# A change to a kernel

A Trainium2 kernel in Tile. Each change is traced through the code before it is run; then its result is given, and at the end why.

## The inputs

From the reference program:

~~~python
D_MODEL = 2048
BATCH = 1
SEQ = 256
DEPTH = 2
SGU_CHUNK = 128
SGU_GROUPS = 8
SGU_HEAD = 128
SGU_WIDTH = SGU_GROUPS * SGU_HEAD
MLA_HEADS = 8
MLA_Q_RANK = 512
MLA_KV_RANK = 512
MLA_NOPE = 128
MLA_ROPE = 64
MLA_V = 128
ROPE_THETA = 10000.0
ATTN_BLOCK = 128
HYB_IN = 2 * SGU_WIDTH + MLA_Q_RANK + MLA_KV_RANK + MLA_ROPE
HYB_MIX = SGU_WIDTH + MLA_HEADS * MLA_V
SSM_INNER = 2 * D_MODEL
SSM_HEAD_DIM = 64
SSM_HEADS = SSM_INNER // SSM_HEAD_DIM
SSM_GROUPS = 8
SSM_STATE = 128
SSM_CONV = 5
SSM_CHUNK = 256
SSM_CONV_CH = SSM_INNER + 2 * SSM_GROUPS * SSM_STATE
SSM_IN = SSM_INNER + SSM_CONV_CH + 2 * SSM_HEADS
FFN_HIDDEN = 4 * D_MODEL
N_EVEN = (DEPTH + 1) // 2
N_ODD = DEPTH // 2
EPS = 1e-6
kernel_name = 'hybrid_gmlp_mla_mamba2_adaln_encoder'
_first_inputs = setup_inputs
~~~

The reference program's inputs, by name, type and shape:

~~~text
x: float32 [1, 256, 2048]
c: float32 [1, 2048]
positions: int32 [1, 256]
ada_w: float32 [2, 2048, 12288]
ada_b: float32 [2, 12288]
norm_mix_g: float32 [2, 2048]
norm_ffn_g: float32 [2, 2048]
ffn_w1: float32 [2, 2048, 8192]
ffn_w2: float32 [2, 8192, 2048]
hyb_w_in: float32 [1, 2048, 3136]
sgu_norm_g: float32 [1, 1024]
sgu_w: float32 [1, 8, 128, 128]
sgu_b: float32 [1, 8, 128]
mla_q_norm_g: float32 [1, 512]
mla_kv_norm_g: float32 [1, 512]
mla_w_uq: float32 [1, 512, 1536]
mla_w_ukv: float32 [1, 512, 2048]
hyb_w_out: float32 [1, 2048, 2048]
ssm_w_in: float32 [1, 2048, 10368]
ssm_conv_w: float32 [1, 5, 6144]
ssm_conv_b: float32 [1, 6144]
ssm_dt_bias: float32 [1, 2, 64]
ssm_a_log: float32 [1, 2, 64]
ssm_d: float32 [1, 64]
ssm_norm_g: float32 [1, 4096]
ssm_w_out: float32 [1, 4096, 2048]
final_norm_g: float32 [2048]
~~~

## The kernel

This version passes the check below. Parts that the changes do not touch are left out, as marked.

~~~python
import math
from contextlib import ExitStack
import concourse.bass as bass
import concourse.tile as tile
from concourse import mybir
from concourse._compat import with_exitstack
F32 = mybir.dt.float32
F32R = mybir.dt.float32r
I32 = mybir.dt.int32
AF = mybir.ActivationFunctionType
ALU = mybir.AluOpType
AX = mybir.AxisListType
P = 128
S = 256
D = 2048
HALF = D // 2
KT = D // P
EPS = 1e-6
HEADS = 8
SCALE = (128 + 64) ** -0.5
GELU_C = math.sqrt(2.0 / math.pi)
PC = {}
# ... lines 23 to 30 left out
NPRM = _o
CC = {"ident": (0, 128), "rot": (128, 256), "invf": (256, 257), "tf": (257, 769), "tb": (769, 1281)}
NCST = 1281
SH1, SC1, G1, SH2, SC2, G2 = range(6)
ON_PE = (0, G1)
BY_TILE = ((0, SC1), (0, SH1), *((l, j) for l in range(2) for j in (SC2, SH2, G2)))
# ... lines 37 to 56 left out
):
    nc = tc.nc
    keep = ctx.enter_context(tc.tile_pool(name="keep", bufs=1))
    acts = {"A": ctx.enter_context(tc.tile_pool(name="actA", bufs=16))}
    wp = ctx.enter_context(tc.tile_pool(name="wp", bufs=3))
    ev = ctx.enter_context(tc.tile_pool(name="ev", bufs=9))
    pso = ctx.enter_context(tc.tile_pool(name="pso", bufs=4, space=bass.MemoryType.PSUM))
    ps1 = ctx.enter_context(tc.tile_pool(name="ps1", bufs=1, space=bass.MemoryType.PSUM))
    psm = ctx.enter_context(tc.tile_pool(name="psm", bufs=3, space=bass.MemoryType.PSUM))
    dram = ctx.enter_context(tc.tile_pool(name="dram", bufs=1, space=bass.MemoryType.DRAM))
    def sc(dt=F32):
        return ev.tile([P, S], dt, name="s")
    def bank():
        return psm.tile([P, 2 * S], F32, name="m")
    def pair():
        return acts["B"].tile([P, 2, S], F32, name="B")
    def flat(a):
        return a.rearrange("p a t -> p (a t)")
    cT = keep.tile([P, KT], F32, name="cT")
    nc.sync.dma_start(cT, cT_d)
    cst = keep.tile([P, 257], F32, name="cst")
# ... lines 78 to 81 left out
    x = keep.tile([P, KT, S], F32, name="x")
    for i in range(4):
        nc.sync.dma_start(x[:, 4 * i:4 * i + 4, :], xT[:, 4 * i:4 * i + 4, :])
    prm = keep.tile([P, NPRM], F32, name="prm")
# ... lines 86 to 90 left out
    def pr(name, i=None, n=1):
        a, b = PC[name]
        return prm[:, a:b] if i is None else prm[:, a + i:a + i + n]
    avg = {}
    for n in (D, 512):
        avg[n] = keep.tile([P, P], F32, name=f"avg{n}")
        nc.vector.memset(avg[n], 1.0 / n)
    epsc = keep.tile([P, 2], F32, name="epsc")
# ... lines 99 to 101 left out
    nc.scalar.activation(condT := keep.tile([P, KT], F32, name="condT"), cT, AF.Tanh, scale=0.5)
    nc.vector.scalar_tensor_tensor(condT, condT, 1.0, cT, op0=ALU.add, op1=ALU.mult)
    nc.vector.tensor_scalar(condT, condT, 0.5, None, op0=ALU.mult)
    def spread_cond(pool):
        cond = pool.tile([P, D], F32, name="cond")
        nc.gpsimd.dma_start(cond, cr_d[0].partition_broadcast(P))
        for i in range(4):
            v = cond[:, i * 512:(i + 1) * 512]
            pc = bank()
            nc.scalar.activation(pc, v, AF.Tanh, scale=0.5)
            nc.vector.scalar_tensor_tensor(v, pc, 1.0, v, op0=ALU.add, op1=ALU.mult)
        return cond
# ... lines 114 to 118 left out
    def more(*pools):
        for name, r in rings.items():
            r[1:] = [(wp, 3)] + [(pool, n[name]) for pool, n in pools if n.get(name)]
        stream["look"] = sum(n for _, n in rings["whi"][1:]) - 1
    def slot(name, width, dt=F32):
        i, pools = rings[name][0], rings[name][1:]
        rings[name][0] += 1
        i %= sum(n for _, n in pools)
        for pool, n in pools:
            if i < n:
                return pool.tile([P, width], dt, name=name, bufs=n)
            i -= n
    more()
    def load(src):
        raw = slot("raw", D)
        nc.sync.dma_start(raw, src)
        return raw
# ... lines 136 to 149 left out
    def chunk():
        stream["used"] += 1
        return 2 * stream["used"] - 2
    def cut(w, a, n):
        st = stream
        i = w + a // HALF
        while len(st["halves"]) <= i + st["look"] and (st["cur"] or st["next"] < len(st["src"])):
            next_half()
        hi, lo = st["halves"][i]
        a %= HALF
        return hi[:, a:a + n], lo[:, a:a + n]
    def mm(o, w, s, act, first, last, clear=True):
        hi, lo = cut(w, s * P, P)
        if o.shape[-1] == S:
            for n, (a, b) in enumerate(((hi, 0), (hi, 1), (lo, 0))):
                nc.tensor.matmul(
                    o, a, act[:, b, :], start=clear and first and n == 0, stop=last and n == 2,
                    skip_group_check=True,
                )
            return
        nc.tensor.matmul(o, hi, flat(act), start=first, stop=False, skip_group_check=True)
        nc.tensor.matmul(o[:, :S], lo, act[:, 0, :], start=False, stop=last, skip_group_check=True)
    def acc_tile():
        return pso.tile([P, 2 * S], F32, name="o")
    def spare_bank():
        return ps1.tile([P, 2 * S], F32, name="p1")
    def gemm(hl, single=False):
        o = acc_tile()
        if single:
            o = o[:, :S]
        n = len(hl)
        for k in range(n):
            if k % KT == 0:
                w = chunk()
            mm(o, w, k % KT, hl[k], k == 0, k == n - 1)
        return o
    def gemm4(hl, n=None, spare=True, feed=None, hook=None, single=False):
        os = [spare_bank() if spare and m == 0 else acc_tile() for m in range(4)]
        if single:
            os = [o[:, :S] for o in os]
        n = n or len(hl)
        for k in range(n):
            if feed is not None:
                feed(k)
            if k % 4 == 0:
                w = chunk()
            for m in range(4):
                mm(os[m], w, (k % 4) * 4 + m, hl[k], k == 0, k == n - 1)
            if hook is not None:
                hook(k)
        return os
    def gemm16(hl, feed):
        banks = [spare_bank()] + [acc_tile() for _ in range(4)] + [bank() for _ in range(3)]
        os = [b[:, i * S:(i + 1) * S] for b in banks for i in range(2)]
        for k in range(KT):
            feed(k)
            w = chunk()
            for m in range(16):
                mm(os[m], w, m, hl[k], k == 0, k == KT - 1, m % 2 == 0)
        return os
    def total(o, bias=None, scale=None, out=None):
        if o.shape[-1] == S:
            r = sc() if out is None else out
            if bias is not None:
                nc.scalar.activation(r, o, AF.Identity, bias=bias)
            elif scale is not None:
                nc.scalar.activation(r, o, AF.Copy, scale=scale)
            else:
                nc.scalar.copy(r, o)
            return r
        b = sc()
        if bias is not None:
            nc.scalar.activation(b, o[:, S:], AF.Identity, bias=bias)
        elif scale is not None:
            nc.scalar.activation(b, o[:, S:], AF.Copy, scale=scale)
        else:
            nc.scalar.copy(b, o[:, S:])
        r = sc() if out is None else out
        if scale is not None:
            nc.vector.scalar_tensor_tensor(r, o[:, :S], scale, b, op0=ALU.mult, op1=ALU.add)
        else:
            nc.vector.tensor_tensor(r, o[:, :S], b, op=ALU.add)
        return r
    def split_into(hl, a):
        nc.scalar.copy(hl[:, 0, :], a)
        nc.vector.tensor_tensor(hl[:, 1, :], a, hl[:, 0, :].bitcast(F32), op=ALU.subtract)
        return hl
    def split(a, tag, pool=None):
        return split_into((pool or acts[tag]).tile([P, 2, S], F32R, name=tag), a)
    mod = {(l, j): keep.tile([P, KT], F32, name=f"mod{l}{j}") for l in range(2) for j in range(6)}
# ... lines 240 to 268 left out
    def ada_sum(l, j, t, raw):
        m = mod[l, j]
        ins = nc.vector.scalar_tensor_tensor(
            raw, raw, 0.5, state["cond"], op0=ALU.mult, op1=ALU.mult, accum_out=m[:, t:t + 1]
        )
        if state["pin"]:
            state["pin"] -= 1
            tc.keep_in_program_order(ins)
        if t == KT - 1 and (l, j) not in BY_TILE:
            t0 = KT // 2 if (l, j) == ON_PE else 0
            nc.vector.tensor_tensor(m[:, t0:], m[:, t0:], pr("adab", (l * 6 + j) * KT + t0, KT - t0), op=ALU.add)
    def ada_queue(js, over, skip=0):
        state["todo"] += js
        state["rate"] = len(state["todo"]) / over
        state["due"] = -skip * state["rate"]
    def ada_units():
        state["due"] += state["rate"]
        while state["due"] >= 1.0 and state["todo"]:
            state["due"] -= 1.0
            ada_unit(*state["todo"].pop(0))
    def ada_held():
        held, state["hold"] = state["hold"] or [], None
        for u in held:
            ada_sum(*u)
    def ada_flush():
        while state["todo"]:
            ada_unit(*state["todo"].pop(0))
    def units(*js):
        return [(l, j, t) for l, j in js for t in range(KT)]
    def gains(l, name, j):
        g = keep.tile([P, KT], F32, name=f"gs{l}{name}")
        nc.vector.scalar_tensor_tensor(g, mod[l, j], 1.0, pr(name), op0=ALU.add, op1=ALU.mult)
        return g
    def sumsq(a, acc, first):
        if first:
            nc.scalar.activation(acc, a, AF.Square)
            return
        sq = sc()
        nc.scalar.activation(sq, a, AF.Square)
        nc.vector.tensor_tensor(acc, acc, sq, op=ALU.add)
    def tables():
        tc.keep_in_program_order(nc.scalar.preload_act_table_set("natural_log_exp_and_others"))
    def rsqrts(rs, vs, eps):
        for r, v in zip(rs, vs):
            nc.scalar.activation(r, v, AF.Ln, bias=eps)
        for r in rs:
            nc.scalar.activation(r, r, AF.Exp, scale=-0.5)
        for r, v in zip(rs, vs):
            t = sc()[:, :r.shape[-1]]
            nc.vector.scalar_tensor_tensor(t, v, eps, r, op0=ALU.add, op1=ALU.mult)
            nc.vector.scalar_tensor_tensor(t, t, -0.5, r, op0=ALU.mult, op1=ALU.mult)
            nc.vector.scalar_tensor_tensor(r, t, 1.5, r, op0=ALU.add, op1=ALU.mult)
    def colmean(parts, n):
        ms = bank()[:, :S]
        for i, a in enumerate(parts):
            nc.tensor.matmul(ms, avg[n], a, start=i == 0, stop=i == len(parts) - 1, skip_group_check=True)
        return ms
    def rms(parts, n):
        r = ev.tile([P, S], F32, name="rstd", bufs=1)
        rsqrts([r], [colmean(parts, n)], eps1)
        return r
    def xstats():
        return keep.tile([P, 2, S], F32, name="xacc", tag="xacc", bufs=1)
    def xstat(acc, t):
        if t == KT - 1:
            tc.keep_in_program_order(nc.vector.tensor_tensor(acc[:, 1, :], x[:, t, :], x[:, t, :], op=ALU.mult))
        else:
            sumsq(x[:, t, :], acc[:, 0, :], t == 0)
    def h_tile(t, r, gs, sh, fast=False):
        n = sc()
        nc.vector.tensor_tensor(n, x[:, t, :], r, op=ALU.mult)
        h = acts["A"].tile([P, 2, S], F32R, name="A")
        if fast:
            nc.scalar.activation(h[:, 0, :], n, AF.Identity, bias=sh, scale=gs)
            nc.vector.tensor_scalar(n, n, gs, sh, op0=ALU.mult, op1=ALU.add)
            nc.vector.tensor_tensor(h[:, 1, :], n, h[:, 0, :].bitcast(F32), op=ALU.subtract)
            return h
        nc.scalar.activation(n, n, AF.Identity, bias=sh, scale=gs)
        return split_into(h, n)
    def feeder(acc, cols):
        r = rms([acc[:, 0, :], acc[:, 1, :]], D)
        state["pin"] = 3
        hl = []
        def feed(k):
            if k == 1:
                ada_held()
            while len(hl) < min(k + 4, KT):
                t = len(hl)
                hl.append(h_tile(t, r, *cols(t), t < 2))
        return hl, feed
    def need(l, j, t):
        if (l, j, t) in state["todo"]:
            state["todo"].remove((l, j, t))
            ada_unit(l, j, t)
    def bias(l, j, t):
        i = (l * 6 + j) * KT + t
        return pr("adab")[:, i:i + 1]
    def by_tile(l, name, jc, jh, t):
        need(l, jc, t)
        need(l, jh, t)
        gs, sh = mod[l, jc][:, t:t + 1], mod[l, jh][:, t:t + 1]
        nc.vector.scalar_tensor_tensor(gs, gs, bias(l, jc, t), pr(name, t), op0=ALU.add, op1=ALU.mult)
        nc.vector.tensor_tensor(sh, sh, bias(l, jh, t), op=ALU.add)
        return gs, sh
    def columns(gs, sh):
        return lambda t: (gs[:, t:t + 1], sh[:, t:t + 1])
    def add_x(t, o, g):
        for i in range(o.shape[-1] // S):
            nc.vector.scalar_tensor_tensor(
                x[:, t, :], o[:, i * S:(i + 1) * S], g[:, t:t + 1], x[:, t, :], op0=ALU.mult, op1=ALU.add
            )
    def ffn(l, hl, feed, acc, rest, over, then=None, extra=(), done=lambda: None):
        g2 = mod[l, G2]
        with ExitStack() as es:
            fp = es.enter_context(tc.tile_pool(name="fp", bufs=1))
            b2 = None
            more(*extra, (fp, dict(raw=1, whi=1, wlo=1)))
            for half in range(2):
                hid = []
                def f1(o):
                    t = total(o)
                    nc.vector.scalar_tensor_tensor(t, t, 0.0, t, op0=ALU.max, op1=ALU.mult)
                    hid.append(split(t, "B") if len(hid) < 16 else split(t, "B2", b2))
                os = []
                if half == 0:
                    os = gemm16(hl, feed)
                    done()
                    more((fp, dict(raw=1, whi=1, wlo=1)))
                    b2 = es.enter_context(tc.tile_pool(name="b2", reuse_waits="tile", bufs=16))
                    ada_queue(units((l, G2)) + rest, over)
                for o in os:
                    f1(o)
                for m in range(len(os), 32):
                    f1(gemm(hl))
                for m in range(KT):
                    if half == 0:
                        need(l, G2, m)
                        nc.vector.tensor_tensor(g2[:, m:m + 1], g2[:, m:m + 1], bias(l, G2, m), op=ALU.add)
                    if half == 1 and m == KT - 1:
                        tables()
                        more()
                    add_x(m, gemm(hid, half == 1 and m == KT - 1), g2)
                    if half == 1:
                        xstat(acc, m)
                        if then is not None:
                            then(m)
    def rotary(cos, sin, pi_):
        ang = sc()
        k = sc()
        nc.vector.tensor_copy(ang, pi_)
        nc.vector.tensor_scalar(ang, ang, invf, None, op0=ALU.mult)
        magic = 1.5 * 2.0 ** 23
        nc.vector.tensor_scalar(k, ang, 1.0 / (2.0 * math.pi), magic, op0=ALU.mult, op1=ALU.add)
        nc.vector.tensor_scalar(k, k, magic, None, op0=ALU.subtract)
        rest, e = 2.0 * math.pi, 5
        for i in range(4):
            part = math.floor(rest * 2.0 ** e) / 2.0 ** e if i < 3 else rest
            nc.vector.scalar_tensor_tensor(ang, k, -part, ang, op0=ALU.mult, op1=ALU.add)
            rest -= part
            e += 8
        lim = 3.1415925
        nc.vector.tensor_scalar(k, ang, lim, -lim, op0=ALU.min, op1=ALU.max)
        nc.scalar.activation(sin, k, AF.Sin)
        nc.vector.tensor_scalar(ang, ang, math.pi / 2, None, op0=ALU.add)
        nc.vector.tensor_scalar(k, ang, math.pi, None, op0=ALU.is_gt)
        nc.vector.scalar_tensor_tensor(ang, k, -2.0 * math.pi, ang, op0=ALU.mult, op1=ALU.add)
        nc.vector.tensor_scalar(k, ang, lim, -lim, op0=ALU.min, op1=ALU.max)
        nc.scalar.activation(cos, k, AF.Sin)
    def start(cos, sin, first, pool):
        with tc.tile_pool(name="sp", reuse_waits="tile", bufs=1) as sp:
            more((pool, dict(raw=3)), (sp, dict(raw=4)))
            pairs = []
            for i in range(8):
                sq = sp.tile([P, 2, S], F32, name="sq", bufs=3) if i else sp.tile([P, 2, S], F32, name="sq0")
# ... lines 443 to 448 left out
            def feed(k):
                while len(hl) < min(k + 2, KT):
                    t = len(hl)
                    gs, sh = by_tile(0, "mix0", SC1, SH1, t)
                    n = sp.tile([P, S], F32, name="h32", bufs=4)
                    nc.vector.tensor_tensor(n, x[:, t, :], r, op=ALU.mult)
                    nc.scalar.activation(n, n, AF.Identity, bias=sh, scale=gs)
                    h32.append(n)
                    hl.append(split(n, "A"))
            pi_ = sp.tile([P, S], I32, name="pi", bufs=1)
# ... lines 459 to 461 left out
            for kt in range(KT):
                feed(kt)
                if kt == 4:
                    rotary(cos, sin, pi_)
# ... lines 466 to 470 left out
                for ch in range(2):
                    for tt in range(2):
                        nc.tensor.matmul(
                            ov[tt][ch], h32[kt][:, tt * P:(tt + 1) * P], w[:, ch * 512:(ch + 1) * 512],
                            start=kt == 0, stop=kt == KT - 1, skip_group_check=True,
                        )
                if kt == KT - 1:
# ... lines 478 to 480 left out
                for m in range(8):
                    nc.tensor.matmul(
                        oq[m], w[:, (8 + m) * P:(9 + m) * P], h32[kt],
                        start=kt == 0 and m % 2 == 0, stop=kt == KT - 1, skip_group_check=True,
                    )
        return hl, ov, oq
    def hybrid(acc, pool):
        cos = pool.tile([P, S], F32, name="cos")
        sin = pool.tile([P, S], F32, name="sin")
# ... lines 490 to 498 left out
        hl, ov, oq = start(cos, sin, first, pool)
        acts["B"] = ctx.enter_context(tc.tile_pool(name="actB", reuse_waits="tile", bufs=16))
        state["rate"] = 1.0
        with ExitStack() as es:
            hp = es.enter_context(tc.tile_pool(name="hp", reuse_waits="tile", bufs=1))
            ht = es.enter_context(tc.tile_pool(name="ht", reuse_waits="tile", bufs=2))
            g1 = mod[0, G1]
            def t512():
                return ht.tile([P, 2, S], F32, name="t512", bufs=3)
            state["rows"] = t512
            accq = hp.tile([P, S], F32, name="accq")
            acck = hp.tile([P, S], F32, name="acck")
            def latent(o, t, a, name):
                r = o
                sumsq(r, a, t == 0)
                hlt = acts["B"].tile([P, 2, S], F32R, name="B")
                g = pr(name, t)
                nc.scalar.activation(hlt[:, 0, :], r, AF.Copy, scale=g)
                nc.vector.scalar_tensor_tensor(
                    hlt[:, 1, :], r, g, hlt[:, 0, :].bitcast(F32), op0=ALU.mult, op1=ALU.subtract
                )
                return hlt
            qlat = [latent(oq[t], t, accq, "qn") for t in range(4)]
            klat = [latent(oq[4 + t], t, acck, "kvn") for t in range(4)]
            wst = [flat(pair()) for _ in range(2)]
            bst = [flat(pair()) for _ in range(2)]
            for i in range(2):
                nc.gpsimd.dma_start(wst[i], wsT[:, i * 512:(i + 1) * 512])
                nc.gpsimd.dma_start(bst[i], bs[i * 512:(i + 1) * 512].partition_broadcast(P))
            vg = [[flat(pair()) for _ in range(2)] for _ in range(2)]
            for tt in range(2):
                for ch in range(2):
                    nc.scalar.copy(vg[tt][ch], ov[tt][ch])
            def rope(dst, q):
                rq = bank()[:, :S]
                nc.tensor.matmul(rq, rot, q, start=True, stop=True)
                t = sc()
                nc.vector.tensor_tensor(t, rq, sin, op=ALU.mult)
                nc.vector.tensor_tensor(dst, q, cos, op=ALU.mult)
                nc.vector.tensor_tensor(dst, dst, t, op=ALU.add)
            def gelu2(dst, src, n):
                a = sc() if n == S else flat(t512())
                nc.scalar.activation(a, src, AF.Square, scale=math.sqrt(0.044715))
                nc.vector.scalar_tensor_tensor(a, a, 1.0, src, op0=ALU.add, op1=ALU.mult)
                nc.scalar.activation(a, a, AF.Tanh, scale=GELU_C)
                nc.vector.scalar_tensor_tensor(dst, a, 1.0, src, op0=ALU.add, op1=ALU.mult)
            mv = hp.tile([P, 2, 2], F32, name="mv")
            rv = hp.tile([P, 2], F32, name="rv")
            sts = [hp.tile([P, 2, 6], F32, name=f"st{tt}") for tt in range(2)]
            def v_gelu(tt, ch):
                gelu2(vg[tt][ch], vg[tt][ch], 512)
                nc.vector.bn_stats(sts[tt][:, ch, :], vg[tt][ch])
                if ch == 1:
                    nc.vector.bn_aggr(mv[:, tt, :], sts[tt])
            rq, rk = accq, acck
            rkc = hp.tile([P, 2], F32, name="rkc")
            def norms():
                pm = bank()
                nc.tensor.matmul(pm[:, 0:S], avg[512], accq, start=True, stop=True)
                nc.tensor.matmul(pm[:, S:], avg[512], acck, start=True, stop=True)
                pk = bank()
                for tt in range(2):
                    nc.tensor.matmul(
                        pk[:, tt:tt + 1], acck[:, tt * P:(tt + 1) * P], avg[512][:, 0:1], start=True, stop=True
                    )
                rsqrts([rq, rk, rkc], [pm[:, 0:S], pm[:, S:], pk[:, 0:2]], eps1)
                rsqrts([rv], [mv[:, :, 1]], epsc[:, 1:2])
            def v_norm(tt, ch):
                nc.vector.tensor_scalar(
                    vg[tt][ch], vg[tt][ch], mv[:, tt, 0:1], rv[:, tt:tt + 1], op0=ALU.subtract, op1=ALU.mult
                )
            ug = []
            for g in range(8):
                if g < 4:
                    v_gelu(g // 2, g % 2)
                elif g == 6:
                    norms()
                u = total(gemm(hl, True))
                t = hp.tile([P, S], F32, name=f"u{g}")
                gelu2(t, u, S)
                ug.append(t)
            for i in range(4):
                v_norm(i // 2, i % 2)
            kpe = total(gemm(hl, True))
            kr = sc()
            rope(kr, kpe)
            kAB = hp.tile([P, 2, S], F32, name="kAB")
            nc.gpsimd.memset(kAB, 0.0)
            nc.scalar.copy(kAB[0:64, 0, :], kr[0:64])
            nc.scalar.copy(kAB[64:128, 1, :], kr[64:128])
            qn, qr, kn = [], [], []
            slots = []
            def half_a():
                if not slots:
                    t = acts["A"].tile([P, 2, S], F32, name="A")
                    slots.extend([t[:, 0, :], t[:, 1, :]])
                return slots.pop(0)
            def low_rank(lat):
                w = chunk()
                for i in range(4):
                    o = acc_tile()
                    o = o[:, :S]
                    for kt in range(4):
                        hi, lo = cut(w, (i * 4 + kt) * P, P)
                        for n, (a, b) in enumerate(((hi, 0), (hi, 1), (lo, 0))):
                            nc.tensor.matmul(
                                o, a, lat[kt][:, b, :], start=kt == 0 and n == 0, stop=kt == 3 and n == 2,
                                skip_group_check=True,
                            )
                    yield o
            mixed = []
            def gate_tile(g):
                pm = bank()[:, :S]
                s = slice((g % 4) * P, (g % 4 + 1) * P)
                for tt in range(2):
                    nc.tensor.matmul(
                        pm[:, tt * P:(tt + 1) * P], vg[tt][g // 4][:, s], wst[g // 4][:, s], start=True, stop=True
                    )
                t = sc()
                nc.vector.scalar_tensor_tensor(
                    t.rearrange("p (a i) -> p a i", a=2), pm.rearrange("p (a i) -> p a i", a=2), pr("sgu", g),
                    bst[g // 4][:, s][:, None, :].to_broadcast([P, 2, P]), op0=ALU.mult, op1=ALU.add,
                )
                nc.vector.scalar_tensor_tensor(ug[g], t, 0.5, ug[g], op0=ALU.mult, op1=ALU.mult)
            state["rate"] = 0.4
            for j in range(3):
                for i, o in enumerate(low_rank(qlat)):
                    m = 4 * j + i
                    q = half_a()
                    if m < 8:
                        nc.vector.tensor_tensor(q, o, rq, op=ALU.mult)
                        qn.append(q)
                    else:
                        r = sc()
                        nc.vector.tensor_tensor(r, o, rq, op=ALU.mult)
                        rope(q, r)
                        qr.append(q)
            for j in range(2):
                for i, o in enumerate(low_rank(klat)):
                    q = half_a()
                    nc.vector.tensor_tensor(q, o, rk, op=ALU.mult)
# ... lines 640 to 642 left out
            for ch in range(2):
                w = chunk()
                ov = [acc_tile(), acc_tile()]
                for kt in range(4):
                    hi, lo = cut(w, kt * 512, 512)
                    for tt in range(2):
                        s = slice(tt * P, (tt + 1) * P)
                        for n, (a, b) in enumerate(((0, hi), (0, lo), (1, hi))):
                            nc.tensor.matmul(
                                ov[tt], klat[kt][:, a, s], b,
                                start=kt == 0 and n == 0, stop=kt == 3 and n == 2, skip_group_check=True,
                            )
                for tt in range(2):
                    va[tt, ch] = flat(acts["A"].tile([P, 2, S], F32, name="A"))
                    nc.scalar.activation(va[tt, ch], ov[tt], AF.Copy, scale=rkc[:, tt:tt + 1])
            mixed += [split(t, "B") for t in ug]
            def head_scores(h):
                s = bank()
                sv = s.rearrange("p (a t) -> p a t", a=2)
                for qt in range(2):
                    c = slice(qt * P, (qt + 1) * P)
                    nc.tensor.matmul(sv[:, qt, :], qn[h][:, c], kn[h], start=True, stop=False, skip_group_check=True)
                    nc.tensor.matmul(
                        sv[:, qt, :], qr[h // 2][:, c], kAB[:, h % 2, :], start=False, stop=True, skip_group_check=True
                    )
                mx = ht.tile([P, 2], F32, name="mx")
                nc.vector.tensor_reduce(mx, sv, axis=AX.X, op=ALU.max)
                nc.vector.tensor_scalar(mx, mx, -SCALE, None, op0=ALU.mult)
                p = t512()
                sm = ht.tile([P, 2], F32, name="sm")
                for qt in range(2):
                    nc.scalar.activation(
                        p[:, qt, :], sv[:, qt, :], AF.Exp, bias=mx[:, qt:qt + 1], scale=SCALE, accum_out=sm[:, qt:qt + 1]
                    )
                nc.vector.reciprocal(sm, sm)
                for qt in range(2):
                    nc.scalar.activation(p[:, qt, :], p[:, qt, :], AF.Copy, scale=sm[:, qt:qt + 1])
                return p
            def head_out(h, p):
                pt = bank().rearrange("p (a t) -> p a t", a=2)
                for qt in range(2):
                    for kt in range(2):
                        nc.tensor.transpose(pt[:, kt, qt * P:(qt + 1) * P], p[:, qt, kt * P:(kt + 1) * P], ident)
                ps = t512()
                nc.scalar.copy(ps, pt)
                o = bank()[:, :S]
                for kt in range(2):
# ... lines 690 to 701 left out
            state["rate"] = 0.75
            os = gemm4(mixed, spare=False, single=True)
            for m in range(KT):
                if m == KT - 1:
                    tables()
                if m == 13:
                    state["hold"] = []
                add_x(m, os[m] if m < 4 else gemm(mixed, True), g1)
                xstat(acc, m)
    def mamba(hl, feed):
        y2 = [None] * 32
        with ExitStack() as es:
            mp = es.enter_context(tc.tile_pool(name="mp", reuse_waits="tile", bufs=1))
            mt = es.enter_context(tc.tile_pool(name="mt", reuse_waits="tile", bufs=2))
            more((mp, dict(whi=1, wlo=1)))
            tri = [pair() for _ in range(2)]
            for d in range(2):
                nc.gpsimd.dma_start(flat(tri[d]), cst_d[:, 257 + d * 512:769 + d * 512])
            hcw = mp.tile([P, 240], F32, name="hcw")
            nc.scalar.mul(hcw, pr("cw"), 0.5)
            hcb = mp.tile([P, 48], F32, name="hcb")
            nc.scalar.mul(hcb, pr("cb"), 0.5)
            xps = [mp.tile([P, S + 4], F32, name=f"xp{i}") for i in range(3)]
            for xp in xps:
                nc.gpsimd.memset(xp, 0.0)
            cnt = [0]
            def conv_silu(o, ch, dst):
                xp = xps[cnt[0] % 3]
                cnt[0] += 1
                total(o, out=xp[:, 2:2 + S])
                v = sc()
                nc.scalar.activation(
                    v, xp[:, 0:S], AF.Identity, bias=hcb[:, ch:ch + 1], scale=hcw[:, ch * 5:ch * 5 + 1]
                )
                for i in range(1, 5):
                    nc.vector.scalar_tensor_tensor(
                        v, xp[:, i:i + S], hcw[:, ch * 5 + i:ch * 5 + i + 1], v, op0=ALU.mult, op1=ALU.add
                    )
                th = sc()
                nc.scalar.activation(th, v, AF.Tanh)
                nc.vector.scalar_tensor_tensor(dst, th, 1.0, v, op0=ALU.add, op1=ALU.mult)
            cumD = dram.tile([P, S], F32, name="cumD")
            dtT = mp.tile([P, 2, P], F32, name="dtT")
            cumT = mp.tile([P, 2, P], F32, name="cumT")
            def decay(o):
                dx = total(o, bias=pr("dtb"))
                e, s, s2, q = sc(), sc(), sc(), sc()
                both = pair()
                dt, dA = both[:, 0, :], both[:, 1, :]
                nc.vector.scalar_tensor_tensor(e, dx, -1.0, dx, op0=ALU.mult, op1=ALU.max)
                nc.scalar.activation(e, e, AF.Exp, scale=-1.0)
                nc.vector.tensor_scalar(s, e, 2.0, None, op0=ALU.add)
                nc.vector.reciprocal(s, s)
                nc.vector.tensor_tensor(s, s, e, op=ALU.mult)
                nc.vector.tensor_tensor(s2, s, s, op=ALU.mult)
                nc.vector.tensor_scalar(q, s2, 2.0 / 17, None, op0=ALU.mult)
                for n in (15, 13, 11, 9, 7, 5, 3):
                    nc.vector.scalar_tensor_tensor(q, q, 2.0 / n, s2, op0=ALU.add, op1=ALU.mult)
                nc.vector.scalar_tensor_tensor(q, q, 2.0, s, op0=ALU.add, op1=ALU.mult)
                nc.vector.scalar_tensor_tensor(dt, dx, 0.0, q, op0=ALU.max, op1=ALU.add)
                ea = mt.tile([P, 1], F32, name="ea", bufs=1)
                nc.scalar.activation(ea, pr("alog"), AF.Exp)
                nc.vector.tensor_scalar(dA, dt, ea, -1.0, op0=ALU.mult, op1=ALU.mult)
                return dt, dA
            def sums(dt, dA):
                pt = bank()
                for i, src in enumerate((dt, dA)):
                    for tt in range(2):
                        nc.tensor.transpose(
                            pt[:, (i * 2 + tt) * P:(i * 2 + tt + 1) * P], src[:, tt * P:(tt + 1) * P], ident
                        )
                dAT = sc().rearrange("p (a t) -> p a t", a=2)
                nc.scalar.copy(flat(dtT), pt[:, :S])
                nc.scalar.copy(flat(dAT), pt[:, S:])
                pc = bank()
                for d in range(2):
                    for tt in range(2):
                        nc.tensor.matmul(
                            pc[:, d * S:(d + 1) * S], dAT[:, tt, :], tri[d][:, tt, :],
                            start=tt == 0, stop=tt == 1, skip_group_check=True,
                        )
                cum = pair()[:, 0, :]
                nc.scalar.copy(cum[0:64], pc[0:64, 0:S])
                nc.scalar.copy(cum[64:128], pc[64:128, S:])
                nc.gpsimd.dma_start(cumD, cum)
                return cum
            def turn(cum):
                pn = bank()
                for tt in range(2):
                    nc.tensor.transpose(pn[:, tt * P:(tt + 1) * P], cum[:, tt * P:(tt + 1) * P], ident)
                nc.scalar.copy(flat(cumT), pn[:, :S])
            later = []
            step = [0]
            def after(n, fn, *a):
                later.append((step[0] + n, fn, a))
            def tick(n):
                step[0] = n
                due = [t for t in later if t[0] <= n]
                later[:] = [t for t in later if t[0] > n]
                for _, fn, a in due:
                    fn(*a)
            ysqs = []
            class Group:
                def __init__(self, g):
                    self.g = g
                    self.xs = [None] * 4
                    self.zt = [None] * 4
                    self.ws = {}
                    self.cu = [None] * 4
                    n = 10 * g
                    plan = [(3, self.products)] + [(5 + t, self.x_tokens, t) for t in range(4)]
                    plan += [(9 + t, self.y_tile, t) for t in range(4)]
                    plan += [(i if g else max(i, 5), self.weights, k // 2, k % 2) for k, i in enumerate((5, 6, 7, 8, 9, 10, 10, 11))]
                    plan += [(i, self.load_cu, t) for t, i in enumerate((3, 4, 7, 9))]
                    later.extend((n + i, fn, a) for i, fn, *a in plan)
                def load_cu(self, t):
                    h0 = self.g * 8 + t * 2
                    self.cu[t] = mt.tile([P, 2, 2, S], F32, name="cu", bufs=2)
                    nc.gpsimd.dma_start(
                        self.cu[t], cumD.rearrange("(d h) t -> d h t", d=2)[:, h0:h0 + 2, :].partition_broadcast(P)
                    )
                def b_tile(self, o):
                    self.bT = mt.tile([P, S], F32, name="bT", bufs=1)
                    conv_silu(o, 32 + self.g, self.bT)
                def c_tile(self, o):
                    self.cT = mt.tile([P, S], F32, name="cT", bufs=1)
                    conv_silu(o, 40 + self.g, self.cT)
                def products(self):
                    pc = bank()
                    for tt in range(2):
                        nc.tensor.matmul(
                            pc[:, tt * S:(tt + 1) * S], self.bT[:, tt * P:(tt + 1) * P], self.cT, start=True, stop=True
                        )
                    cb = self.cb = mt.tile([P, 2, 384], F32, name="cb", bufs=1)
                    nc.scalar.copy(cb[:, 0, 0:256], pc[:, 0:256])
                    nc.scalar.copy(cb[:, 1, 128:384], pc[:, 256:512])
                    def side(dst, src, sign):
                        nc.gpsimd.affine_select(
                            dst, src, pattern=[[sign, P]], compare_op=ALU.is_ge, fill=0.0, base=0,
                            channel_multiplier=-sign,
                        )
                    side(cb[:, 0, 256:384], cb[:, 0, 0:128], -1)
                    side(cb[:, 0, 0:128], cb[:, 0, 0:128], 1)
                    side(cb[:, 1, 0:128], cb[:, 1, 256:384], 1)
                    side(cb[:, 1, 256:384], cb[:, 1, 256:384], -1)
                def x_tile(self, t, o):
                    xt = self.xs[t] = mt.tile([P, S], F32, name="xs", bufs=4)
                    conv_silu(o, self.g * 4 + t, xt)
                def x_tokens(self, t):
                    if t == 0:
                        self.xT = mt.tile([P, 2, 512], F32, name="xT", bufs=1)
                    px = bank()
                    for tt in range(2):
                        nc.tensor.transpose(px[:, tt * P:(tt + 1) * P], self.xs[t][:, tt * P:(tt + 1) * P], ident)
                    nc.scalar.copy(
                        self.xT[:, :, t * P:(t + 1) * P], px[:, :S].rearrange("p (a q) -> p a q", a=2)
                    )
                def weights(self, t, hh):
                    h = self.g * 8 + t * 2 + hh
                    w = self.ws[t, hh] = mt.tile([P, 2, 384], F32, name="ww", bufs=4)
                    for tt in range(2):
                        fi = slice(0, 256) if tt == 0 else slice(128, 256)
                        bi = slice(0, 128) if tt == 0 else slice(0, 256)
                        nf = fi.stop - fi.start
                        nc.scalar.activation(
                            w[:, tt, 0:nf], self.cu[t][:, 0, hh, fi], AF.Relu, bias=cumT[:, tt, h:h + 1], scale=-1.0
                        )
                        nc.scalar.activation(
                            w[:, tt, nf:384], self.cu[t][:, 1, hh, bi], AF.Relu,
                            bias=cumT[:, tt, 64 + h:65 + h], scale=-1.0,
                        )
                    nc.scalar.activation(w, w, AF.Exp, scale=-1.0)
                    for tt, cut_ in enumerate((256, 128)):
                        for d, (c0, c1) in enumerate(((0, cut_), (cut_, 384))):
                            nc.vector.scalar_tensor_tensor(
                                w[:, tt, c0:c1], w[:, tt, c0:c1], dtT[:, tt, d * 64 + h:d * 64 + h + 1],
                                self.cb[:, tt, c0:c1], op0=ALU.mult, op1=ALU.mult,
                            )
                    nc.vector.tensor_tensor(w[:, :, 0:P], w[:, :, 0:P], w[:, :, 256:384], op=ALU.add)
                def z_tile(self, t, o):
                    z = total(o, scale=0.5)
                    zt = self.zt[t] = mt.tile([P, S], F32, name="zt", bufs=3)
                    nc.scalar.activation(zt, z, AF.Tanh)
                    nc.vector.scalar_tensor_tensor(zt, zt, 1.0, z, op0=ALU.add, op1=ALU.mult)
                def y_tile(self, t):
                    j = self.g * 4 + t
                    py = spare_bank()
                    for n, (tt, i0, i1, w0) in enumerate(((0, 0, 256, 0), (1, 128, 256, 0), (1, 0, 128, 128))):
                        for hh in range(2):
                            c0 = t * P + hh * 64
                            nc.tensor.matmul(
                                py[hh * 64:(hh + 1) * 64, i0:i1], self.xT[:, tt, c0:c0 + 64],
                                self.ws[t, hh][:, tt, w0:w0 + i1 - i0], start=n == 0, stop=n == 2, skip_group_check=True,
                            )
                    if j % 2 == 0:
                        Group.ybuf = pair()
                    y = y2[j] = Group.ybuf[:, j % 2, :]
                    nc.vector.scalar_tensor_tensor(
                        y, self.xs[t], pr("d", j), py[:, :S], op0=ALU.mult, op1=ALU.add
                    )
                    nc.vector.tensor_tensor(y, y, self.zt[t], op=ALU.mult)
                    if t == 0:
                        ysqs.append(mt.tile([P, S], F32, name="ysq", bufs=4))
                    sumsq(y, ysqs[-1], t == 0)
                    if j in (7, 15, 23):
                        after(2, self.norms, j // 4 - 1)
                        for i in range(8):
                            after(3 + i, self.scale_y, j - 7 + i)
                @staticmethod
                def norms(g0):
                    m = bank()
                    ms = [m[:, n * S:(n + 1) * S] for n in range(2)]
                    for n in range(2):
                        nc.tensor.matmul(ms[n], avg[512], ysqs[g0 + n], start=True, stop=True)
                    rsqrts(ysqs[g0:g0 + 2], ms, eps1)
                @staticmethod
                def scale_y(j):
                    nc.vector.scalar_tensor_tensor(
                        y2[j], y2[j], pr("sn", j), ysqs[j // 4], op0=ALU.mult, op1=ALU.mult
                    )
            os = gemm4(hl, KT, feed=feed, single=True)
            dt, dA = decay(os[0])
            for g in range(8):
                gr = Group(g)
                tiles_ = [gr.b_tile, gr.c_tile] + [lambda o, t=t: gr.x_tile(t, o) for t in range(4)]
                tiles_ += [lambda o, t=t: gr.z_tile(t, o) for t in range(4)]
                for i, fn in enumerate(tiles_):
                    if g == 7 and i == 8:
                        more()
                    o = os[1 + i] if g == 0 and i < 3 else gemm(hl, True)
                    if g == 0 and i == 2:
                        cum = sums(dt, dA)
                    if g == 0 and i == 5:
                        turn(cum)
                    if g > 0 or i >= 4:
                        tick(10 * g + i)
                    fn(o)
            ya = [split(y2[j], "A") for j in range(16)]
            tables()
            while later:
                tick(step[0] + 1)
            Group.norms(6)
        def rest(k):
            j = 16 + k
            if j < 32:
                if j >= 24:
                    Group.scale_y(j)
                ya.append(split(y2[j], "B") if j < 31 else split_into(last, y2[j]))
        return ya, rest
    def mamba_out(ya, rest, acc, pool):
        with tc.tile_pool(name="op", reuse_waits="tile", bufs=1) as op:
            def hook(k):
                rest(k)
                if k == 6:
                    more((op, dict(raw=2)))
            os = gemm4(ya, 32, hook=hook)
            for m in range(KT):
                if m == 4:
                    state["cond"] = spread_cond(pool)
                    ada_queue(units((1, SH2)), 20)
                if m == KT - 1:
                    tables()
                    more()
                add_x(m, os[m] if m < 4 else gemm(ya, m == KT - 1), mod[1, G1])
                xstat(acc, m)
            ada_flush()
    acc = xstats()
    last = keep.tile([P, 2, S], F32R, name="last")
    with tc.tile_pool(name="c1", bufs=1, side="right") as c1:
        state["cond"] = spread_cond(c1)
        cx_stack = ExitStack()
        cx = cx_stack.enter_context(tc.tile_pool(name="cx", bufs=1, reuse_waits="tile", side="right"))
        hybrid(acc, cx)
        ada_queue([], 16)
        hl, feed = feeder(acc, lambda t: by_tile(0, "ffn0", SC2, SH2, t))
        acc = xstats()
        ffn(0, hl, feed, acc, units((1, SC1), (1, SH1), (1, G1), (1, SC2)), 108, extra=((cx, dict(raw=3)),), done=cx_stack.close)
        ada_flush()
    hl, feed = feeder(acc, columns(gains(1, "mix1", SC1), mod[1, SH1]))
    acc = xstats()
    ya, rest = mamba(hl, feed)
    c2 = ctx.enter_context(tc.tile_pool(name="c2", reuse_waits="tile", bufs=1))
    mamba_out(ya, rest, acc, c2)
    hl, feed = feeder(acc, lambda t: by_tile(1, "ffn1", SC2, SH2, t))
    acc = xstats()
    ffn(1, hl, feed, acc, [], 30, lambda m: nc.scalar.activation(x[:, m, :], x[:, m, :], AF.Copy, scale=pr("fin", m)))
    r = rms([acc[:, 0, :], acc[:, 1, :]], D)
    for i, j in ((0, 1), (1, 4), (4, 8), (8, 12), (12, 16)):
        v = x[:, i:j, :]
        nc.vector.tensor_tensor(v, v, r[:, None, :].to_broadcast([P, j - i, S]), op=ALU.mult)
        nc.sync.dma_start(out[:, i:j, :], v)
_ORDER = ["xT", "cT", "cr", "pos", "prm", "cst", "wsT", "bs", "ada", "w_st", "w_hyb", "w_f1", "w_f2", "w_ssm", "w_so"]
def _layout(inp):
# ... lines 995 to 997 left out
    def cols(v):
        return np.asarray(v).reshape(-1, P).T
    def tiles(w):
        k, n = w.shape
        return w.reshape(k // P, P, n // P, P).transpose(2, 1, 0, 3)
    def first4(w):
        t = tiles(w[:, :512])
        t = t.reshape(4, P, -1, 4, P)
        return t.transpose(2, 1, 3, 0, 4).reshape(-1, P, KT * P)
    def first16(w):
        return w[:, :D].reshape(-1, P, D)
    def wide(w):
        k = w.shape[0]
        return w.reshape(k // 512, 4, P, 512).transpose(0, 2, 1, 3).reshape(k // 512, P, D)
    def deep(w):
        t = tiles(w)
        n = t.shape[0]
        return t.reshape(n, P, 2, KT * P).transpose(0, 2, 1, 3).reshape(2 * n, P, KT * P)
    flat = lambda t: t.reshape(t.shape[0], P, -1)
    a = {}
    a["xT"] = inp["x"][0].T.reshape(KT, P, S).transpose(1, 0, 2)
# ... lines 1019 to 1031 left out
    for m in range(P):
        if m % 64 < 32:
            rot[m + 32, m] = -1.0
        else:
            rot[m - 32, m] = 1.0
    half = 32
# ... lines 1038 to 1041 left out
    a["cst"] = np.concatenate([np.eye(P, dtype=f32), rot, np.tile(invf, 4)[:, None], tf, tb], axis=1)
    a["wsT"] = inp["sgu_w"][0].transpose(2, 0, 1).reshape(P, 8 * P)
    a["bs"] = inp["sgu_b"][0].reshape(-1)
    ada = inp["ada_w"].transpose(0, 2, 1).reshape(192, P, D).copy()
    l, j = ON_PE
    ada[(l * 6 + j) * KT:(l * 6 + j) * KT + KT // 2] = (
# ... lines 1048 to 1055 left out
    def small(wm):
        t = tiles(wm)
        return t.reshape(t.shape[0] // 4, 4, P, 4, P).transpose(0, 2, 1, 3, 4).reshape(-1, P, D)
# ... lines 1059 to 1061 left out
    a["w_hyb"] = np.concatenate([
        flat(tiles(u)), flat(tiles(np.concatenate([kp, kp], axis=1))),
        small(uq), small(ukv[:, :, :128].reshape(512, 1024)), wide(uv[:, :512]), wide(uv[:, 512:]),
        first4(wo), flat(tiles(wo[:, 512:])),
    ])
    a["w_f1"] = np.stack([
        np.concatenate([first16(w1), flat(tiles(w1[:, D:]))]) for w1 in inp["ffn_w1"]
    ])
    a["w_f2"] = np.stack([
# ... lines 1071 to 1077 left out
    w = np.concatenate([dt] + order, axis=1)
    a["w_ssm"] = np.concatenate([first4(w), flat(tiles(w[:, 512:]))])
    wo = inp["ssm_w_out"][0]
    a["w_so"] = np.concatenate([first4(wo), deep(wo[:, 512:])])
    return a
def kernel(**inputs):
# ... lines 1084 to 1089 left out
    for name in _ORDER:
        a = _np.ascontiguousarray(laid[name])
        arrays[f"in_{name}_dram"] = a
        args.append(nc.dram_tensor(f"in_{name}_dram", a.shape, mybir.dt.from_np(a.dtype), kind="ExternalInput").ap())
    args.append(nc.dram_tensor("out_0_dram", (P, KT, S), F32, kind="ExternalOutput").ap())
# ... lines 1095 to 1100 left out
~~~

## The check

Each version is built for the chip and then run in the instruction-level simulator with its race detector on. The run must end, and the outputs must be finite and agree with the reference within bounds. A version can fail by a data race, a semaphore race, a deadlock, NaN or inf, wrong values, a read of memory that it has not written, or a refusal by the build. The simulator fills memory that was never written with NaN and refuses most reads of bytes that still belong to an earlier tile. Tile gives a tile its slot at its first write; tiles of one tag take their slots in the order in which the code first writes them, while other ready work may be reordered; a deadlock over slots is found when the kernel is built.

## Change 1, to the kernel above

~~~diff
--- before.py
+++ after.py
@@ -742,7 +742,7 @@
                 nc.vector.scalar_tensor_tensor(dst, th, 1.0, v, op0=ALU.add, op1=ALU.mult)
             cumD = dram.tile([P, S], F32, name="cumD")
             dtT = mp.tile([P, 2, P], F32, name="dtT")
-            cumT = mp.tile([P, 2, P], F32, name="cumT")
+            lnT = mp.tile([P, 2, P], F32, name="lnT")
             def decay(o):
                 dx = total(o, bias=pr("dtb"))
                 e, s, s2, q = sc(), sc(), sc(), sc()
@@ -771,8 +771,13 @@
                             pt[:, (i * 2 + tt) * P:(i * 2 + tt + 1) * P], src[:, tt * P:(tt + 1) * P], ident
                         )
                 dAT = sc().rearrange("p (a t) -> p a t", a=2)
-                nc.scalar.copy(flat(dtT), pt[:, :S])
+                nc.vector.tensor_scalar(flat(dtT), pt[:, :S], 1e-37, None, op0=ALU.max)
                 nc.scalar.copy(flat(dAT), pt[:, S:])
+                e = sc()
+                nc.scalar.activation(flat(lnT), flat(dtT), AF.Ln)
+                nc.scalar.activation(e, flat(lnT), AF.Exp, scale=-1.0)
+                nc.vector.tensor_tensor(e, e, flat(dtT), op=ALU.mult)
+                nc.vector.scalar_tensor_tensor(flat(lnT), e, -1.0, flat(lnT), op0=ALU.add, op1=ALU.add)
                 pc = bank()
                 for d in range(2):
                     for tt in range(2):
@@ -789,7 +794,7 @@
                 pn = bank()
                 for tt in range(2):
                     nc.tensor.transpose(pn[:, tt * P:(tt + 1) * P], cum[:, tt * P:(tt + 1) * P], ident)
-                nc.scalar.copy(flat(cumT), pn[:, :S])
+                nc.vector.tensor_tensor(flat(lnT), flat(lnT), pn[:, :S], op=ALU.subtract)
             later = []
             step = [0]
             def after(n, fn, *a):
@@ -864,19 +869,12 @@
                         bi = slice(0, 128) if tt == 0 else slice(0, 256)
                         nf = fi.stop - fi.start
                         nc.scalar.activation(
-                            w[:, tt, 0:nf], self.cu[t][:, 0, hh, fi], AF.Relu, bias=cumT[:, tt, h:h + 1], scale=-1.0
+                            w[:, tt, 0:nf], self.cu[t][:, 0, hh, fi], AF.Exp, bias=lnT[:, tt, h:h + 1]
                         )
                         nc.scalar.activation(
-                            w[:, tt, nf:384], self.cu[t][:, 1, hh, bi], AF.Relu,
-                            bias=cumT[:, tt, 64 + h:65 + h], scale=-1.0,
+                            w[:, tt, nf:384], self.cu[t][:, 1, hh, bi], AF.Exp, bias=lnT[:, tt, 64 + h:65 + h]
                         )
-                    nc.scalar.activation(w, w, AF.Exp, scale=-1.0)
-                    for tt, cut_ in enumerate((256, 128)):
-                        for d, (c0, c1) in enumerate(((0, cut_), (cut_, 384))):
-                            nc.vector.scalar_tensor_tensor(
-                                w[:, tt, c0:c1], w[:, tt, c0:c1], dtT[:, tt, d * 64 + h:d * 64 + h + 1],
-                                self.cb[:, tt, c0:c1], op0=ALU.mult, op1=ALU.mult,
-                            )
+                    nc.vector.scalar_tensor_tensor(w, w, 3e38, self.cb, op0=ALU.min, op1=ALU.mult)
                     nc.vector.tensor_tensor(w[:, :, 0:P], w[:, :, 0:P], w[:, :, 256:384], op=ALU.add)
                 def z_tile(self, t, o):
                     z = total(o, scale=0.5)
@@ -919,7 +917,7 @@
                     nc.vector.scalar_tensor_tensor(
                         y2[j], y2[j], pr("sn", j), ysqs[j // 4], op0=ALU.mult, op1=ALU.mult
                     )
-            os = gemm4(hl, KT, feed=feed, single=True)
+            os = gemm4(hl, KT, feed=feed)
             dt, dA = decay(os[0])
             for g in range(8):
                 gr = Group(g)
@@ -928,7 +926,7 @@
                 for i, fn in enumerate(tiles_):
                     if g == 7 and i == 8:
                         more()
-                    o = os[1 + i] if g == 0 and i < 3 else gemm(hl, True)
+                    o = os[1 + i] if g == 0 and i < 3 else gemm(hl)
                     if g == 0 and i == 2:
                         cum = sums(dt, dA)
                     if g == 0 and i == 5:
~~~

### Trace

1. The diff, hunk by hunk.
 - `cumT` in pool `mp` becomes `lnT`, with the same shape `[P, 2, P]`.
 - In `sums`, `dtT` is written by VectorE as max(pt, 1e-37). A tile `e = sc()` (tag "s", 9 slots) is added, with Ln, Exp, multiply and a correction into `lnT`.
 - In `turn`, the copy into `cumT` becomes `lnT - pn`, in place.
 - In `weights`, two Relu for each `tt`, one Exp and four VectorE multiplies become two Exp for each `tt` with bias `lnT` and one `min`/`mult` over `w` and `cb`.
 - `gemm4(hl, KT, feed=feed)` and `gemm(hl)` in `mamba` lose `single`, so their outputs are 512 columns wide.

2. Is the name `cumT` still read anywhere? Its printed uses were the allocation, `turn` and the two Relu biases, and all are replaced. `mamba` has no left-out lines between those places, so no stale reader remains.

3. Is `lnT` complete before it is read? The loop for g = 0 runs as follows.
 - At i = 2, `sums(dt, dA)` writes all 256 columns of `flat(lnT)`, once by Ln and once by the correction.
 - At i = 4, `tick(4)` runs entries due at 3 and 4: `products` and `load_cu` 0 and 1.
 - At i = 5, `turn(cum)` is called before `tick(5)`. The first `weights` entry for g = 0 is at `max(5, 5)` = 5, so it comes after `turn`.
 - Groups 1 to 7 start at step 10 or later and only read.

 The read of `lnT` therefore follows both writes in program order, and Tile orders the engines on tracked accesses.

4. Do the indices of `lnT` match? In `sums`, `pt[:, :S]` holds the transposes of `dt`, token on the partition and column `tt*128 + d*64 + h`. In `turn`, `pn[:, tt*P:(tt+1)*P]` is the transpose of `cum`, whose rows 0:64 are d = 0 and 64:128 are d = 1. The biases `lnT[:, tt, h:h+1]` and `lnT[:, tt, 64+h:65+h]` pick those columns. The removed multiplies used `d*64 + h`, so the dt direction agrees.

5. Algebra. The old weight was exp(-relu(cumT - cu)) * dt * cb. The new one is exp(cu + ln dt - cumT) * cb. They agree wherever cumT >= cu. `dA` is -dt*exp(alog), non-positive, so a running sum falls along its direction, and cumT >= cu holds for every pair left unmasked. Elsewhere `cb` must be zero.

6. Is `cb` zero everywhere else?
 - tt = 0: columns 0:128 keep i >= p, 128:256 are later targets, and 256:384 (backward, targets 0..127) keep i <= p.
 - tt = 1: columns 0:128 (forward, targets 128..255) keep i >= p, 128:256 are backward targets 0..127, and 256:384 keep i <= p.

 All 768 columns of `cb` are written by the copies and the four `side` calls. The masked entries get `fill=0.0`. The old cuts, 256 then 128, cover the same columns, so one multiply over `[P, 2, 384]` replaces four.

7. Can the masked region give NaN? There cu - cumT is positive, over at most 127 steps. Exp overflows if the sum passes about 88.7 minus ln dt, and the Trainium skill's page on ScalarE says +Inf into exp yields +Inf. The next instruction is `scalar_tensor_tensor(w, w, 3e38, self.cb, op0=ALU.min, op1=ALU.mult)`. It takes min(inf, 3e38) = 3e38 first, and 3e38 * 0 = 0, so inf * 0 never occurs. 3e38 is below the fp32 maximum of 3.4e38. The unmasked weights are at most about dt, so the clamp does not alter them. An inf could exist in `w` between the two instructions. Whether it does depends on drawn `dt` and `alog` values not printed here. This stays the open risk, since the check also names inf on the way.

8. Can the logarithm go wrong? `dtT` is at least 1e-37, above the smallest normal 1.18e-38, so Ln is finite near -85.2 at worst. Exp with scale -1 gives at most about 1e37, finite. `e*dtT` is 1 + small, and `lnT = (e - 1) + lnT` is a Newton correction with the right sign: if the logarithm is too small by d, e is about 1 + d. Rounding `lnT` at magnitude |cum| of a few hundred costs about 1e-5 relative, comparable with rounding `cum` itself.

9. Are operands legal? `tensor_scalar` reads one PSUM tensor and writes SBUF. The subtraction in `turn` reads `lnT` from SBUF and `pn` from PSUM, so one PSUM tensor input. VectorE and ScalarE both read bank `pt`; the hazard is a bank collision, and Tile serializes a same-bank pair of two engines within a tensor. `flat(lnT)` is `[P, 256]`, as is `e`.

10. The wider gemm. In `mm` with 512 columns, `hi` times `flat(act)` runs with `start=first`, then `lo` adds to `o[:, :S]` with `start=False`. The products are hi*h0, lo*h0 and hi*h1, the same three as before, with the last in the upper half. `total` adds that half through `b` for all its forms. The k = 0 start clears the bank and sets bits on all 512 columns, so the low-half add accumulates. The output fills 2 KiB, exactly one bank. Each accumulator already reserves that bank.

11. Consumers of wide outputs. `decay` passes `bias`: b carries the bias once and the low half is added without it. `z_tile` passes scale 0.5: b is scaled by ScalarE and the low half by `scale` in VectorE, so both halves are scaled. `conv_silu` passes `out=xp[:, 2:258]`, 256 columns; the pads keep the memset zero.

12. Slots of tag "s". `decay` now holds b and dx, then e, s, s2 and q: six at most. `sums` adds dAT and e. `conv_silu` uses b, v and th. Nine slots exceed each chain, so no cycle appears. For PSUM, `gemm4` takes `spare_bank` plus three `pso` tiles, as before. `spare_bank` is released once `decay` has read `os[0]`, before the first `y_tile` at step 9.

13. Weighing. No race, unwritten read, illegal operand or slot cycle was found, and the algebra agrees. The riskiest new access is the Exp over masked positions, closed numerically by `op0=ALU.min` with 3e38 ahead of the multiply by zero. What remains is a finite-value check on the overflowing intermediate, which the printed lines neither confirm nor exclude. The forecast is a pass, with inf on the way as the main alternative.

Verdict before the run: it passes the check (chance of passing: 66 in 100).

### Result

The version produced NaN or inf.

~~~text
NonfiniteError: dt.float32@cu_10595_set+512:[[1024, 128], [1, 128]]_acted has 6585 nonfinite elements, 40.191650390625%
~~~

## Trying a fix

Step 7's open risk is the fault. Offset 512 with 128 columns of `cu` is the backward `Exp`, d = 1, hh = 0, tt = 0; its 6585 nonfinite results are 40.19% of 128 x 128. `min` with 3e38 comes too late, so the exponent needs bounding before each `Exp`.

~~~diff
--- before.py
+++ after.py
@@ -869,11 +869,14 @@
                         bi = slice(0, 128) if tt == 0 else slice(0, 256)
                         nf = fi.stop - fi.start
-                        nc.scalar.activation(
-                            w[:, tt, 0:nf], self.cu[t][:, 0, hh, fi], AF.Exp, bias=lnT[:, tt, h:h + 1]
+                        nc.vector.tensor_scalar(
+                            w[:, tt, 0:nf], self.cu[t][:, 0, hh, fi], lnT[:, tt, h:h + 1], 80.0,
+                            op0=ALU.add, op1=ALU.min,
                         )
-                        nc.scalar.activation(
-                            w[:, tt, nf:384], self.cu[t][:, 1, hh, bi], AF.Exp, bias=lnT[:, tt, 64 + h:65 + h]
+                        nc.vector.tensor_scalar(
+                            w[:, tt, nf:384], self.cu[t][:, 1, hh, bi], lnT[:, tt, 64 + h:65 + h], 80.0,
+                            op0=ALU.add, op1=ALU.min,
                         )
-                    nc.vector.scalar_tensor_tensor(w, w, 3e38, self.cb, op0=ALU.min, op1=ALU.mult)
+                    nc.scalar.activation(w, w, AF.Exp)
+                    nc.vector.tensor_tensor(w, w, self.cb, op=ALU.mult)
                     nc.vector.tensor_tensor(w[:, :, 0:P], w[:, :, 0:P], w[:, :, 256:384], op=ALU.add)
                 def z_tile(self, t, o):
~~~

Every exponent is now at most 80, so `Exp` stays near 5.5e34 at most, and masked entries become zero against `cb`. Unmasked exponents are at most ln dt, far below 80. All 768 columns of `w` are written first, and no tile is added. The remaining risk is accuracy: `lnT` rounds ln dt at the magnitude of the running sum, which the steep decay makes large, and the bounds are not printed. A pass is more likely than not. Chance of passing: 77 in 100.

The patched version passed the check.

The pass confirms that with every exponent capped at 80 no nonfinite value remains and the outputs stay within bounds, so the accuracy risk did not show; the patched version was not run on a chip. The patch cures the overflow. It gives up the bias folded into `Exp`: four `tensor_scalar` calls per head are added on VectorE, while one `Exp` and one multiply by `self.cb` serve all of `w`.

## Why change 1 failed

The rule comes from the check: "NaN or inf" is a failure, and the run shows that the result of an intermediate instruction counts. A later `min` and a zero mask do not undo it. Before the change, `AF.Relu` kept cumT - cu at zero or above, so `Exp` with `scale=-1.0` gave at most 1 on masked positions too.

On a chip, `min` with 3e38 and the zeros of `cb` would likely give 0 (not run); the Trainium skill's page on ScalarE gives +Inf for a +Inf input, not the value on overflow.

The trace in hindsight. Step 7 reached the fault and then left it open: "An inf could exist in `w` between the two instructions. Whether it does depends on drawn `dt` and `alog` values not printed here." Step 13 then weighed it below a pass, calling it "closed numerically by `op0=ALU.min`", although that line runs only after Exp has written.

The trace held evidence for the overflow. Step 8 took |cum| as "a few hundred", while step 7 needed a rise of only about 88.7 minus ln dt over up to 127 masked steps. The two figures were never put side by side. The removed `AF.Relu` was the bound on the exponent, and the added 3e38 clamp only has work to do when Exp overflows or nearly does. Step 7 also reads more into the check than it says: "the check also names inf on the way" is not its wording, which is "NaN or inf" beside outputs that must be finite. That an intermediate counts is shown by the run.

The deciding steps that hold are 5 for the algebra and 6 for the zeros of `cb`; the patched version rests on both.

To carry over. When a change removes what bounded an exponent, a Relu here, and clamps after Exp instead, compute the exponent on every position, masked ones included, against about 88.7, because this check rejects the intermediate inf even if a later min and a zero mask remove it.
